# A transformer block with latent attention, Hyena convolution and routed experts

A Trainium2 kernel in raw Bass, and a series of changes to it. Each change is traced through the code, then its result is given.

The sync engine streams weight blocks from HBM into `ring`, six slots in SBUF, first for a fixed prefix, then in a loop of 4 turns for the gates, 8 output blocks and a loop of 16 turns for the experts. TensorE waits on `full` for a slot, multiplies into the eight PSUM banks `ps[0]` to `ps[7]`, and posts `used` with the last matmul that reads the slot. ScalarE and VectorE drain the banks into views of one SBUF buffer, `arena`, while GPSIMD issues the smaller loads and the stores of the modulation rows. Every order between engines comes from explicit semaphores, and the looped parts compute most of their wait targets from the loop index.

## The inputs

The reference program's inputs, by name, type and shape:

~~~text
x_prompt: float32 [1, 128, 2048]
x_sample: float32 [1, 256, 2048]
cache_kv_c: float32 [1, 1, 128, 256]
cache_k_rope: float32 [1, 1, 128, 64]
c: float32 [1, 2048]
c_ctx: float32 [2048]
w_ada: float32 [1, 2048, 12288]
b_ada: float32 [1, 12288]
w_in: float32 [1, 2048, 8000]
q_norm_g: float32 [1, 512]
kv_norm_g: float32 [1, 256]
w_uq: float32 [1, 512, 1536]
w_ukv: float32 [1, 256, 2048]
w_o_mla: float32 [1, 1024, 2048]
hy_short_w: float32 [1, 3, 3072]
hy_short_b: float32 [1, 3072]
hy_filt_w1: float32 [1, 33, 64]
hy_filt_b1: float32 [1, 64]
hy_filt_freq1: float32 [1, 64]
hy_filt_w2: float32 [1, 64, 64]
hy_filt_b2: float32 [1, 64]
hy_filt_freq2: float32 [1, 64]
hy_filt_w3: float32 [1, 64, 2048]
hy_filt_b3: float32 [1, 2048]
hy_skip: float32 [1, 1024]
w_o_hy: float32 [1, 1024, 2048]
w_out: float32 [1, 2048, 2048]
ln1_g: float32 [1, 2048]
ln1_b: float32 [1, 2048]
ln2_g: float32 [1, 2048]
ln2_b: float32 [1, 2048]
w_router: float32 [1, 2048, 16]
w_gate: float32 [1, 16, 2048, 1024]
w_up: float32 [1, 16, 2048, 1024]
w_down: float32 [1, 16, 1024, 2048]
~~~

## The kernel

This version passes the check below. Parts that the changes do not touch are left out, as marked.

~~~python
from contextlib import ExitStack
import math
import concourse.bass as bass
from concourse import mybir
F32 = mybir.dt.float32
ALU = mybir.AluOpType
ACT = mybir.ActivationFunctionType
AX_X = mybir.AxisListType.X
P = 128
D = 2048
LC, LS = 128, 256
NT = LC + LS
PAST = 128
KD = D // P
GROUPS = ((0, 0, LC), (1, LC, NT))
H, NOPE, ROPE, VH = 8, 128, 64, 128
QL, KVL = 512, 256
HY = 1024
NE, FF = 16, 1024
CAP_C, CAP_S = 2 * LC // NE, 2 * LS // NE
EPS = 1e-6
ALPHA = 2.0 ** 0.25
EMB, HID = 33, 64
SCALE = (NOPE + ROPE) ** -0.5
COL_KV, COL_KR, COL_HY = QL, QL + KVL, QL + KVL + ROPE
COL_GA = COL_HY + 3 * HY
COL_GB = COL_GA + D
TWO_PI_HI = 6.28125
TWO_PI_MID = 0.001934051513671875
TWO_PI_LO = 2.0 * math.pi - TWO_PI_HI - TWO_PI_MID
ROUND = 12582912.0
RING, SLOT = 6, 4096
# ... lines 33 to 45 left out
def build(nc, t, consts, outs, mods_dram):
    stream = prefix_stream()
    N_PRE = len(stream)
    N_OUT = N_PRE + 24
    N_EXP = N_OUT + 8
    y_prompt, y_sample, new_kv, new_kr = outs
    with ExitStack() as ctx:
        def sem(name):
            return ctx.enter_context(nc.semaphore(name))
        ring = ctx.enter_context(nc.sbuf_tensor("ring", [P, RING, SLOT], F32))
        arena = ctx.enter_context(nc.sbuf_tensor("arena", [P, 28600], F32))
        ps = [ctx.enter_context(nc.psum_tensor(f"ps{i}", [P, 512], F32)) for i in range(8)]
        def view(off, *dims, parts=P):
            n = math.prod(dims)
            ap = arena[0:parts, off:off + n]
            if len(dims) == 1:
                return ap
            names = "abcd"[:len(dims)]
            return ap.rearrange("p (%s) -> p %s" % (" ".join(names), " ".join(names)),
                                **{c: d for c, d in zip(names, dims)})
        A_HT, A_MG, A_ACC, A_R = 0, 6144, 12288, 18432
# ... lines 67 to 86 left out
        K_W = 546
# ... lines 88 to 118 left out
        Y = o + 1796
# ... lines 120 to 190 left out
        S = {n: sem(n) for n in names}
        def n_dmas(n):
            return 2 if N_PRE <= n < N_OUT and (n - N_PRE) % 3 == 2 else 1
# ... lines 194 to 200 left out
        for n in range(N_PRE, N_PRE + 6):
            per_turn[n % RING] += 16 * n_dmas(n)
        def slot(n, *dims):
            ap = ring[:, n % RING, 0:math.prod(dims)]
            names_ = "abcd"[:len(dims)]
            return ap.rearrange("p (%s) -> p %s" % (" ".join(names_), " ".join(names_)),
                                **{c: d for c, d in zip(names_, dims)})
        class Chain:
            def __init__(self, eng, s):
                self.eng, self.s, self.n, self.base = eng, s, 0, 0
            def inc(self, ins):
                self.n += 1
                ins.then_inc(self.s, 1)
            def wait(self):
                self.eng.wait_ge(self.s, self.base + self.n)
            def link(self, ins):
                self.inc(ins)
                self.wait()
        def through(eng, n):
            eng.wait_ge(used[n % RING], n // RING + 1)
        w_in_v = t["w_in"][0].rearrange("(k p) n -> p k n", p=P)
        w_ada_v = t["w_ada"][0].rearrange("(k p) n -> p k n", p=P)
# ... lines 223 to 233 left out
        def _(sp):
            for n, (kind, a, b) in enumerate(stream):
                if n >= RING:
                    sp.wait_ge(used[n % RING], n // RING)
                if kind == "ada":
                    dst, src = slot(n, 2, D), w_ada_v[:, 2 * b:2 * b + 2, a * D:(a + 1) * D]
                elif kind == "q":
                    dst, src = slot(n, KD, 256), w_in_v[:, :, a * 256:(a + 1) * 256]
                elif kind == "kv":
                    dst, src = slot(n, KD, KVL), w_in_v[:, :, COL_KV:COL_KR]
                elif kind == "kr":
                    dst, src = slot(n, KD, ROPE), w_in_v[:, :, COL_KR:COL_HY]
                elif kind == "uq":
                    dst, src = slot(n, 4, 768), w_uq_v[:, :, a * 768:(a + 1) * 768]
                elif kind == "ukv":
                    dst, src = slot(n, 2, D), w_ukv_v
                else:
                    c0 = hy_col(a, b)
                    dst, src = slot(n, KD, 256), w_in_v[:, :, c0:c0 + 256]
                sp.dma_start(dst, src).then_inc(full[n % RING], 16)
            with sp.Fori(0, 4) as i:
                for sub in range(2):
                    for j in range(3):
                        n = N_PRE + 3 * sub + j
                        s = n % RING
                        c0 = i * 512 + sub * 256 + (COL_GA, COL_GB, 0)[j]
                        sp.wait_ge(used[s], n // RING)
                        sp.wait_ge(used[s], n // RING + i)
                        if j < 2:
                            sp.dma_start(slot(n, KD, 256), w_in_v[:, :, bass.ds(c0, 256)]).then_inc(full[s], 16)
                        else:
                            for half, w in enumerate((w_oa_v, w_oh_v)):
                                sp.dma_start(slot(n, 2, 8, 256)[:, half], w[:, :, bass.ds(c0, 256)])\
                                  .then_inc(full[s], 16)
            for j in range(8):
                n = N_OUT + j
                sp.wait_ge(used[n % RING], n // RING)
                sp.dma_start(slot(n, KD, 256), w_out_v[:, :, j * 256:(j + 1) * 256]).then_inc(full[n % RING], 16)
            with sp.Fori(0, NE) as e:
                for j in range(12):
                    n = N_EXP + j
                    s = n % RING
                    sp.wait_ge(used[s], n // RING)
                    sp.wait_ge(used[s], n // RING + e * 2)
                    if j < 8:
                        w, k0 = (w_gate_v, w_up_v)[j // 4], 4 * (j % 4)
                        src = w[:, bass.ds(e, 1), k0:k0 + 4, :].rearrange("p e k n -> p (e k) n")
                        sp.dma_start(slot(n, 4, FF), src).then_inc(full[s], 16)
                    else:
                        k0 = 2 * (j - 8)
                        src = w_down_v[:, bass.ds(e, 1), k0:k0 + 2, :].rearrange("p e k n -> p (e k) n")
                        sp.dma_start(slot(n, 2, D), src).then_inc(full[s], 16)
            sp.wait_ge(S["out_ready"], 3)
            sp.dma_start(y_prompt[0], acc[:, 0, :]).then_inc(st_out, 16)
            sp.dma_start(y_sample[0].rearrange("(a p) n -> p a n", p=P), acc[:, 1:3, :]).then_inc(st_out, 16)
            sp.wait_ge(st_out, 32)
            sp.wait_ge(st_kv, 32)
            sp.wait_ge(st_mods, 128)
        @block.gpsimd
        def _(pool):
            def row(ap, parts):
                return ap.partition_broadcast(parts)
            pool.dma_start(kconst, consts["kconst"]).then_inc(ld_const, 16)
            pool.dma_start(c_rows[0:KD], t["c_ctx"].rearrange("(b p) -> b p", p=P)).then_inc(ld_c, 16)
# ... lines 298 to 309 left out
            def load_bada(m):
                for g in range(4):
                    c0 = m * D + g * 512
                    pool.dma_start(stage[32 * g:32 * g + 2, :], row(t["b_ada"][0, c0:c0 + 512], 2)).then_inc(ld_bada, 16)
            load_bada(0)
            pool.wait_ge(S["col_ps"], 1)
# ... lines 316 to 328 left out
            def store_mods(m):
                pool.wait_ge(S["ada_rows"], m + 1)
                for g in range(4):
                    pool.dma_start(mods_dram[m - 2, :, g * 512:(g + 1) * 512], stage[32 * g:32 * g + 2, :])\
                        .then_inc(st_mods, 16)
                pool.wait_ge(st_mods, 64 * (m - 1))
            store_mods(2)
            load_bada(3)
# ... lines 337 to 339 left out
            def load_w3(c, s):
                w = t["hy_filt_w3"][0].rearrange("h (d n) -> h d n", d=2)
                b = t["hy_filt_b3"].rearrange("o (d n) -> o d n", d=2)
                pool.dma_start(w3[0:HID], w[:, :, c * 512:(c + 1) * 512]).then_inc(s, 16)
                pool.dma_start(w3[HID:HID + 1], b[:, :, c * 512:(c + 1) * 512]).then_inc(s, 16)
# ... lines 345 to 349 left out
            store_mods(5)
            pool.wait_ge(S["hy_done"], 12)
            pool.dma_start(window, consts["window"][:, :, 0:512]).then_inc(ld_w3, 16)
            pool.wait_ge(S["kab_done"], 3)
            load_w3(1, ld_w3b)
            pool.dma_start(window, consts["window"][:, :, 512:1024]).then_inc(ld_w3b, 16)
            pool.wait_ge(S["mrg_done"], 16)
            pool.dma_start(acc[:, 0, :], t["x_prompt"][0]).then_inc(ld_x2, 16)
            pool.dma_start(acc[:, 1:3, :], t["x_sample"][0].rearrange("(a p) n -> p a n", p=P)).then_inc(ld_x2, 16)
            for g in range(2):
                pool.dma_start(gate1[:, g, :], row(mods_dram[0, g], P)).then_inc(ld_g1, 16)
            pool.dma_start(ln1[:, 0, :], row(t["ln1_g"][0], P)).then_inc(ld_ln1, 16)
            pool.dma_start(ln1[:, 1, :], row(t["ln1_b"][0], P)).then_inc(ld_ln1, 16)
            pool.dma_start(w_router, t["w_router"][0].rearrange("(k p) n -> p k n", p=P)).then_inc(ld_wr, 16)
            through(pool, N_OUT + 7)
            for j in range(2):
                pool.dma_start(mod_s[:, j, :], row(mods_dram[1 + j, 1], P)).then_inc(ld_mods, 16)
# ... lines 367 to 370 left out
            for half in range(2):
                for j, g in enumerate((1, 0)):
                    p0 = 64 * half + 32 * j
                    src = mods_dram[3, g, half * 1024:(half + 1) * 1024]
                    pool.dma_start(g2[p0:p0 + 32].rearrange("p a b -> p (a b)"), row(src, 32)).then_inc(ld_g2, 16)
            pool.wait_ge(S["lg_ps"], 3)
            pool.dma_start(ln2[:, 0, :], row(t["ln2_g"][0], P)).then_inc(ld_ln2, 16)
            pool.dma_start(ln2[:, 1, :], row(t["ln2_b"][0], P)).then_inc(ld_ln2, 16)
        @block.tensor
        def _(pe):
            def arrive(n):
                pe.wait_ge(full[n % RING], filled[n])
            def release(mm, n):
                mm.then_inc(used[n % RING], 1)
            def ada(n):
                _, m, k = stream[n]
                arrive(n)
                if k == 0 and m >= 2:
                    pe.wait_ge(S["ada_rows"], m - 1)
                if k == 0 and m >= 3:
                    pe.wait_ge(S["pT_done"], H)
                    pe.wait_ge(S["av_done"], H)
                w = slot(n, 2, D)
                for j in range(2):
                    for g in range(4):
                        mm = pe.matmul(ps[6 + m % 2][32 * g:32 * g + 2, :], condT[:, :, 2 * k + j],
                                       w[:, j, g * 512:(g + 1) * 512],
                                       start=(k == 0 and j == 0), stop=(k == 7 and j == 1))
                release(mm, n)
            def rows_to_columns(m):
                pe.wait_ge(S["ada_rows"], m + 1)
                if m:
                    pe.wait_ge(S["col_done"], m)
                for b in range(4):
                    for g in range(4):
                        mm = pe.matmul(ps[2 + g][:, 2 * b:2 * b + 2], stage[32 * g:32 * g + 2, b * P:(b + 1) * P],
                                       ident[32 * g:32 * g + 2, 32 * g:32 * g + 2], start=True, stop=True)
                mm.then_inc(S["col_ps"], 1)
            def attention(n):
                w = slot(n, 2, D)
                pe.wait_ge(S["uq_done"], 12)
                pe.wait_ge(ld_att, 80)
                for p0 in range(4):
                    pe.matmul(ps[p0][:, 0:LS], perm, qR[:, p0, LC:NT], start=True, stop=True)\
                        .then_inc(S["rot_ps"], 1)
                pe.wait_ge(S["ada_rows"], 3)
                for kb in range(4):
                    for half in range(2):
                        pe.transpose(ps[4 + half][:, kb * P:(kb + 1) * P],
                                     ckv[:, kb, half * P:(half + 1) * P], ident)
                    mm = pe.transpose(ps[6][:, kb * P:(kb + 1) * P], kr[:, kb, :], ident)
                mm.then_inc(S["kvT_ps"], 1)
# ... lines 423 to 434 left out
                def keys(h):
                    if h >= 1:
                        pe.wait_ge(S["kT_done"], h)
                    for k in range(2):
                        mm = pe.matmul(ps[0][:, :], w[:, k, h * 256:h * 256 + NOPE], kvT[:, k, :],
                                       start=(k == 0), stop=(k == 1))
                    if h == H - 1:
                        release(mm, n)
                    else:
                        mm.then_inc(S["kT_ps"], 1)
                def scores(h):
# ... lines 446 to 456 left out
                    mm.then_inc(S["sc_ps"], 1)
                def turn(h):
                    pe.wait_ge(S["prob_done"], h + 1)
                    if h >= 1:
# ... lines 461 to 470 left out
                def attend(h):
                    pe.wait_ge(S["pT_done"], h + 1)
                    if h >= 1:
                        pe.wait_ge(S["av_done"], h)
                    pT = probT[:, h % 2, :]
                    hc = slice(h * VH, (h + 1) * VH)
                    pe.matmul(ps[7][:, 0:LC], vals[:, 0, hc], pT[:, 0:P], start=True, stop=True)
                    for kb in range(3):
                        mm = pe.matmul(ps[7][:, LC:NT], vals[:, 1 + kb, hc],
                                       pT[:, P + kb * LS:P + (kb + 1) * LS], start=(kb == 0), stop=(kb == 2))
                    mm.then_inc(S["av_ps"], 1)
# ... lines 482 to 491 left out
            def hyena():
                pe.wait_ge(S["hy_done"], 12)
                pe.wait_ge(ld_dft, 16)
                pe.wait_ge(S["ada_rows"], 6)
                pe.wait_ge(S["ones_done"], 1)
                kp = kn = kf = 0
                for c in range(2):
# ... lines 499 to 507 left out
                    for lat in (1, 0):
# ... lines 509 to 545 left out
                        for b in range(4):
                            out = ps[3 + b][:, LC:NT] if lat else ps[3 + b][:, 0:LC]
                            for cs, src in enumerate((spP, spQ)):
                                for fb in range(nf):
                                    inv = i256[:, cs, fb, :] if lat else i128[:, cs, :]
                                    mm = pe.matmul(out, src[:, fb, b * P:(b + 1) * P], inv,
                                                   start=(cs == 0 and fb == 0), stop=(cs == 1 and fb == nf - 1))
                            if lat == 0 or b == 3:
                                mm.then_inc(S["yT_ps"], 1)
            def gates():
                pe.wait_ge(S["hyT_done"], 8)
                pe.wait_ge(S["av_done"], H)
                with pe.Fori(0, 4) as i:
                    for sub in range(2):
                        n = N_PRE + 3 * sub
                        for j2, bank0 in ((0, 0), (1, 2)):
                            m = n + j2
                            s = m % RING
                            pe.wait_ge(full[s], i * per_turn[s] + filled[m])
                            pe.wait_ge(S[("sig_a", "sig_b")[j2]], i * 2 + sub)
                            w = slot(m, KD, 256)
                            for j in range(2):
                                for k in range(KD):
                                    mm = pe.matmul(ps[bank0 + j][:, 0:NT], w[:, k, j * P:(j + 1) * P],
                                                   hT[:, k, :], start=(k == 0), stop=(k == KD - 1))
                            release(mm, m)
                        m = n + 2
                        s = m % RING
                        pe.wait_ge(full[s], i * per_turn[s] + filled[m])
                        pe.wait_ge(S["mrg_done"], i * 4 + 2 * sub)
                        w = slot(m, 2, 8, 256)
                        for half, src in enumerate((attT, x0T)):
                            for j in range(2):
                                for k in range(8):
                                    mm = pe.matmul(ps[4 + 2 * half + j][:, 0:NT],
                                                   w[:, half, k, j * P:(j + 1) * P], src[:, k, :],
                                                   start=(k == 0), stop=(k == 7))
                        release(mm, m)
            def output_projection():
                pe.wait_ge(S["mrg_done"], 16)
                for j in range(8):
                    n = N_OUT + j
                    arrive(n)
                    if j >= 2:
                        pe.wait_ge(S["wo_done"], 3 * (j - 1))
                    w = slot(n, KD, 256)
                    for tile in range(3):
                        for k in range(KD):
                            mm = pe.matmul(ps[3 * (j % 2) + tile][:, 0:256],
                                           mergedT[:, k, tile * P:(tile + 1) * P], w[:, k, :],
                                           start=(k == 0), stop=(k == KD - 1))
                    release(mm, n)
            def routing():
# ... lines 599 to 610 left out
                for tile in range(3):
                    pe.wait_ge(S["h2T_done"], 4 * (tile + 1))
                    for k in range(KD):
                        mm = pe.matmul(ps[6][:, tile * NE:(tile + 1) * NE], h2T[:, k, tile * P:(tile + 1) * P],
                                       w_router[:, k, :], start=(k == 0), stop=(k == KD - 1))
                    mm.then_inc(S["lg_ps"], 1)
                pe.wait_ge(S["aff_done"], 1)
                for tile in range(3):
                    mm = pe.transpose(ps[7][0:NE, tile * P:(tile + 1) * P], aff[:, tile, :], ident)
                mm.then_inc(S["affT_ps"], 1)
                pe.wait_ge(S["affT_done"], 1)
                for e in range(NE):
                    if e >= 4:
                        pe.wait_ge(S["br_used"], e - 3)
                    pe.matmul(ps[e % 4][:, 0:NT], ident[0:NE, e:e + 1].to_broadcast([NE, P]), affT,
                              start=True, stop=True).then_inc(S["br_ps"], 1)
            def experts():
                pe.wait_ge(S["br_used"], NE)
                with pe.Fori(0, NE) as e:
                    pe.wait_ge(S["pick_done"], e + 1)
                    pe.wait_ge(S["cb_used"], e * 12)
                    for k in range(KD):
                        out = ps[6 + k // 8][:, (k % 8) * 64:(k % 8) * 64 + 48]
                        blk = slice(k * P, (k + 1) * P)
                        pe.matmul(out[:, 0:CAP_S], h2[:, 1, blk], pick[:, 1, :], start=True, stop=False)
                        pe.matmul(out[:, 0:CAP_S], h2[:, 2, blk], pick[:, 2, :], start=False, stop=True)
                        mm = pe.matmul(out[:, CAP_S:48], h2[:, 0, blk], pick[:, 0, 0:CAP_C], start=True, stop=True)
                    mm.then_inc(S["xe_ps"], 1)
                    pe.wait_ge(S["give_done"], e + 1)
                    for tile in range(3):
                        mm = pe.transpose(ps[5][:, tile * P:(tile + 1) * P], give[:, tile, :], ident)
                    mm.then_inc(S["comb_ps"], 1)
                    pe.wait_ge(S["xe_d"], e + 1)
                    pe.wait_ge(S["xe_a"], e + 1)
                    for j in range(8):
                        n = N_EXP + j
                        s = n % RING
                        pe.wait_ge(full[s], e * 32 + exp_fill0[s] + 16 * (1 + j // RING))
                        w = slot(n, 4, FF)
                        for k4 in range(4):
                            k = 4 * (j % 4) + k4
                            for half in range(2):
                                mm = pe.matmul(ps[j // 4][64 * half:64 * half + 64, :], xe[:, k, :],
                                               w[:, k4, half * 512:(half + 1) * 512],
                                               start=(k == 0), stop=(k == KD - 1))
                        release(mm, n)
                    pe.wait_ge(S["hid_done"], e + 1)
                    for b in range(4):
                        mm = pe.transpose(ps[2][:, b * P:(b + 1) * P], hid[:, b * P:(b + 1) * P], ident)
                    mm.then_inc(S["hT_ps"], 1)
                    pe.wait_ge(S["hT_done"], e + 1)
                    for j in range(8, 12):
                        n = N_EXP + j
                        s = n % RING
                        pe.wait_ge(full[s], e * 32 + exp_fill0[s] + 16 * (1 + j // RING))
                        w = slot(n, 2, D)
                        for k2 in range(2):
                            k = 2 * (j - 8) + k2
                            for u in (0, 2, 1, 3):
                                half = u // 2
                                mm = pe.matmul(ps[3 + u % 2][64 * half:64 * half + 64, :],
                                               hidT[:, k % 4, 64 * (k // 4):64 * (k // 4) + 64],
                                               w[:, k2, u * 512:(u + 1) * 512],
                                               start=(k == 0), stop=(k == 7))
                        release(mm, n)
                    pe.wait_ge(S["comb_done"], e + 1)
                    pe.wait_ge(S["ye_done"], e + 1)
                    for q in range(12):
                        tile, u = q // 4, (0, 2, 1, 3)[q % 4]
                        r0 = 64 * (u // 2)
                        if q >= 3:
                            pe.wait_ge(S["cb_used"], e * 12 + q - 2)
                        pe.matmul(ps[5 + q % 3][:, :], comb[r0:r0 + 64, tile, :], ye[r0:r0 + 64, u % 2, :],
                                  start=True, stop=True).then_inc(S["cb_ps"], 1)
            pe.wait_ge(ld_const, 16)
            pe.wait_ge(S["silu_done"], 1)
            pe.transpose(ps[0][:, 0:32], c_rows, ident[0:32, 0:32]).then_inc(S["condT_ps"], 1)
            pe.wait_ge(ld_vec, 64)
# ... lines 689 to 695 left out
                                      acc[:, tile, b * P:(b + 1) * P], ident)
                mm.then_inc(S["xT_ps"], 1)
            pe.wait_ge(ld_filt, 112)
            pe.wait_ge(S["condT_done"], 1)
            pe.matmul(ps[0][0:HID, 0:NT], fw1, feats, start=True, stop=True).then_inc(S["filt_ps"], 1)
            for n in range(8):
                ada(n)
            pe.wait_ge(S["sin_done"], 1)
            pe.wait_ge(S["vec_done"], 1)
            pe.matmul(ps[1][0:HID, 0:NT], fw2, fh1, start=True, stop=True).then_inc(S["filt_ps"], 1)
            for n in range(8, 16):
                ada(n)
                if n == 9:
# ... lines 709 to 713 left out
            for n in range(16, N_PRE):
                kind, a, b = stream[n]
                if kind == "ada":
                    ada(n)
                    continue
                arrive(n)
                if kind == "q":
                    w = slot(n, KD, 256)
                    if a == 0:
                        pe.wait_ge(S["farg_done"], 2)
# ... lines 724 to 732 left out
                elif kind == "kv":
                    w = slot(n, KD, KVL)
                    pe.wait_ge(S["q_done"], 2)
                    pe.wait_ge(S["qsq_done"], 2)
                    for tile in range(3):
# ... lines 738 to 741 left out
                elif kind == "kr":
# ... lines 743 to 748 left out
                    release(mm, n)
                    pe.wait_ge(S["q_done"], 4)
                    pe.wait_ge(S["qsq_done"], 4)
                    for tile in range(3):
# ... lines 753 to 779 left out
                else:
# ... lines 781 to 784 left out
                    if hy_n >= 3:
                        pe.wait_ge(S["hy_done"], hy_n - 2)
                    w = slot(n, KD, 256)
                    for j in range(2):
                        for k in range(KD):
# ... lines 790 to 799 left out
        def _(act):
# ... lines 801 to 808 left out
            act.activation(hdn[0:HID, :], farg, ACT.Sin).then_inc(S["sin_done"], 1)
            act.wait_ge(S["col_done"], 2)
            for b in range(KD):
                act.activation(hT[:, b, 0:LC], hT[:, b, 0:LC], ACT.Identity, bias=modc[:, 0, 0, b:b + 1],
                               scale=modc[:, 1, 0, b:b + 1]).then_inc(S["mod_ctx"], 1)
            for a in range(2):
                for j in range(2):
                    act.wait_ge(S["q_done"], 2 * a + j + 1)
                    act.activation(qsq[:, 2 * a + j, :], ps[2 * a + j][:, 0:NT], ACT.Square)\
                       .then_inc(S["qsq_done"], 1)
            through(act, stream.index(("kr", 0, 0)))
            for tile, bank in enumerate((4, 5, 0)):
                ch.link(act.activation(kv_junk, ps[bank][:, 0:KVL], ACT.Square, accum_out=ss_kv[:, tile:tile + 1]))
            act.activation(kv_junk[:, 0:1], ss_kv[:, 0:1], ACT.Copy).then_inc(S["kv_sq"], 1)
# ... lines 823 to 826 left out
            for a in range(2):
                n = stream.index(("uq", a, 0))
                for j in range(6):
                    if j < 5:
                        act.wait_ge(S["uq_ps"], 5 * a + j + 1)
                    else:
                        through(act, n)
                    dst = qN[:, 4 * a + j, :] if j < 4 else qR[:, 2 * a + j - 4, :]
                    act.activation(dst, ps[j][:, 0:NT], ACT.Copy).then_inc(S["uq_done"], 1)
# ... lines 836 to 843 left out
            def keys_copy(h):
                if h == H - 1:
                    through(act, stream.index(("ukv", 0, 0)))
                else:
                    act.wait_ge(S["kT_ps"], h + 1)
                if h >= 2:
                    act.wait_ge(S["sc_ps"], h - 1)
                act.activation(kT[:, h % 2, :], ps[0][:, :], ACT.Copy).then_inc(S["kT_done"], 1)
            def exps(h):
                act.wait_ge(S["nb_done"], h + 1)
                if h >= 2:
                    act.wait_ge(S["pT_ps"], h - 1)
                b0, b1 = ps[1 + 2 * (h % 2)], ps[2 + 2 * (h % 2)]
                for tile, src, c0, c1 in ((0, b0[:, 0:P], 0, P), (1, b0[:, P:512], P, 512), (2, b1[:, 0:384], 512, 896)):
                    act.activation(prob[:, h % 2, c0:c1], src, ACT.Exp, bias=snb[:, h % 2, tile:tile + 1],
                                   scale=rq[:, tile:tile + 1], accum_out=srs[:, h % 2, tile:tile + 1])\
                       .then_inc(S["exp_done"], 1)
# ... lines 861 to 871 left out
            for n in range(16, N_PRE):
                kind, part, c = stream[n]
                if kind != "hy":
                    continue
                through(act, n)
                if part == 1 and c:
                    act.wait_ge(S["hy_done"], 3 * c - 1)
# ... lines 879 to 891 left out
                    banks = [ps[3], ps[4], ps[5], ps[6]] if lat else [ps[7], ps[0]]
                    nf = 2 if lat else 1
                    for fb in range(nf):
                        act.activation(kSr[:, fb, :], banks[fb][:, :], ACT.Copy)
                        ins = act.activation(kSs[:, fb, :], banks[nf + fb][:, :], ACT.Copy)
                    ins.then_inc(S["kf_done"], 1)
            with act.Fori(0, 4) as i:
                for sub in range(2):
                    for g in range(2):
                        m = N_PRE + 3 * sub + g
                        act.wait_ge(used[m % RING], m // RING + 1 + i)
                        if g == 0:
                            act.wait_ge(S["mrg_done"], i * 4 + 2 * sub)
                        for j in range(2):
                            ins = act.activation(sig[:, g, j, :], ps[2 * g + j][:, 0:NT], ACT.Sigmoid)
                        ins.then_inc(S[("sig_a", "sig_b")[g]], 1)
            for tile in range(3):
                act.wait_ge(S["var_done"], tile + 1)
                act.activation(rstd, rstd, ACT.Sqrt).then_inc(S["std_done"], 1)
                act.wait_ge(S["h2_done"], tile + 1)
                act.activation(acc[:, tile, :], acc[:, tile, :], ACT.Copy, scale=ALPHA).then_inc(S["x1_done"], 1)
            for tile in range(3):
                act.wait_ge(S["lmx_done"], tile + 1)
                act.activation(aff[:, tile, :], logits[:, tile * NE:(tile + 1) * NE], ACT.Exp,
                               bias=lsm[:, tile, 1:2], accum_out=lsm[:, tile, 2:3]).then_inc(S["lexp_done"], 1)
            with act.Fori(0, NE) as e:
                act.wait_ge(S["xe_ps"], e + 1)
                act.activation(xe[:, 8:16, 0:48], ps[7][:, :].rearrange("p (k c) -> p k c", c=64)[:, :, 0:48],
                               ACT.Copy).then_inc(S["xe_a"], 1)
                m = N_EXP + 3
                act.wait_ge(used[m % RING], m // RING + 1 + e * 2)
                act.activation(sil, ps[0][:, :], ACT.Silu).then_inc(S["sil_done"], 1)
            for tile in range(3):
# ... lines 925 to 927 left out
        def _(dve):
# ... lines 929 to 937 left out
            def filter_layer(n, bank):
                dve.wait_ge(S["filt_ps"], n + 1)
                dve.wait_ge(ld_filt, 112)
                if n:
                    dve.wait_ge(S["sin_done"], n)
                link(dve.tensor_scalar(farg, ps[bank][0:HID, 0:NT], fcol[0:HID, 2 * n:2 * n + 1],
                                       fcol[0:HID, 2 * n + 1:2 * n + 2], ALU.add, ALU.mult))
                link(dve.tensor_scalar(frnd, farg, 1.0 / (2.0 * math.pi), ROUND, ALU.mult, ALU.add))
                link(dve.tensor_scalar(frnd, frnd, ROUND, None, ALU.subtract))
                for part in (TWO_PI_HI, TWO_PI_MID, TWO_PI_LO):
                    link(dve.scalar_tensor_tensor(farg, frnd, -part, farg, ALU.mult, ALU.add))
                dve.tensor_scalar(farg, farg, 3.1415925, -3.1415925, ALU.min, ALU.max).then_inc(S["farg_done"], 1)
            def ada_rows(m):
                through(dve, stream.index(("ada", m, 7)))
                dve.wait_ge(ld_bada, 64 * (m + 1))
                for g in range(4):
                    rows = stage[32 * g:32 * g + 2, :]
                    ins = dve.scalar_tensor_tensor(rows, ps[6 + m % 2][32 * g:32 * g + 2, :],
                                                   1.0 if m in (1, 4) else 0.0, rows, ALU.add, ALU.add)
                ins.then_inc(S["ada_rows"], 1)
            def mod_columns(m):
                dve.wait_ge(S["col_ps"], m + 1)
                for g in range(4):
                    ins = dve.tensor_copy(modc[:, m, :, 4 * g:4 * g + 4],
                                          ps[2 + g][:, 0:8].rearrange("p (b c) -> p c b", c=2))
                ch.inc(ins)
                ch.wait()
                dve.sem_inc(S["col_done"], 1)
# ... lines 966 to 974 left out
            for a in range(2):
                through(dve, stream.index(("q", a, 0)))
                for j in range(2):
                    blk = 2 * a + j
                    dve.tensor_scalar(qc[:, blk, :], ps[blk][:, 0:NT], q_g[:, blk:blk + 1], None, ALU.mult)\
                       .then_inc(S["q_done"], 1)
            dve.wait_ge(S["kv_sq"], 1)
            dve.wait_ge(av, 3)
# ... lines 983 to 1019 left out
            def maxima(h):
                dve.wait_ge(S["sc_ps"], h + 1)
                b0, b1 = ps[1 + 2 * (h % 2)], ps[2 + 2 * (h % 2)]
                for tile, src in ((0, b0[:, 0:P]), (1, b0[:, P:512]), (2, b1[:, 0:384])):
                    ins = dve.tensor_reduce(smx[:, h % 2, tile:tile + 1], src, AX_X, ALU.max)
                link(ins)
                dve.scalar_tensor_tensor(snb[:, h % 2, :], smx[:, h % 2, :], -1.0, rq, ALU.mult, ALU.mult)\
                   .then_inc(S["nb_done"], 1)
# ... lines 1028 to 1067 left out
            for c in range(2):
# ... lines 1069 to 1120 left out
                for b in range(4):
# ... lines 1122 to 1124 left out
                        ins = dve.tensor_scalar(yt[:, a0:b0], ps[3 + b][:, a0:b0], rnorm[:, g, blk:blk + 1], None,
                                                ALU.mult)
                    link(ins)
                    link(dve.scalar_tensor_tensor(yt, zT[:, blk, :], skip[:, blk:blk + 1], yt, ALU.mult, ALU.add))
                    link(dve.tensor_tensor(x0T[:, blk, :], x0T[:, blk, :], yt, ALU.mult))
                    dve.sem_inc(S["hyT_done"], 1)
            per = 6
            ch.base, ch.n = ch.base + ch.n, 0
            base = ch.base
            with dve.Fori(0, 4) as i:
                ch.base = i * per + base
                for sub in range(2):
                    m = N_PRE + 3 * sub + 2
                    dve.wait_ge(used[m % RING], m // RING + 1 + i)
                    dve.wait_ge(S["sig_a"], i * 2 + sub + 1)
                    dve.wait_ge(S["sig_b"], i * 2 + sub + 1)
                    for j in range(2):
                        ch.inc(dve.tensor_tensor(gsum[:, j, :], ps[4 + j][:, 0:NT], sig[:, 0, j, :], ALU.mult))
                        link_ = dve.tensor_tensor(sig[:, 1, j, :], ps[6 + j][:, 0:NT], sig[:, 1, j, :], ALU.mult)
                    link(link_)
                    for j in range(2):
                        dst = mergedT[:, bass.ds(i * 4 + 2 * sub + j, 1), :].rearrange("p a b -> p (a b)")
                        dve.tensor_tensor(dst, gsum[:, j, :], sig[:, 1, j, :], ALU.add).then_inc(S["mrg_done"], 1)
                assert ch.n == 6
            ch.base, ch.n = base + 4 * per, 0
            for j in range(8):
                through(dve, N_OUT + j)
                if j == 0:
                    dve.wait_ge(ld_x2, 32)
# ... lines 1154 to 1160 left out
            def normalise(tile, n):
                for q in range(4):
                    ins = dve.bn_stats(stat[:, 6 * q:6 * q + 6], acc[:, tile, q * 512:(q + 1) * 512])
                link(ins)
                link(dve.bn_aggr(mv, stat))
                dve.tensor_scalar(rstd[:, 0:1], mv[:, 1:2], EPS, None, ALU.add).then_inc(S["var_done"], 1)
                dve.wait_ge(S["std_done"], n)
                link(dve.reciprocal(rstd[:, 0:1], rstd[:, 0:1]))
                link(dve.tensor_scalar(acc[:, tile, :], acc[:, tile, :], mv[:, 0:1], rstd[:, 0:1],
                                       ALU.subtract, ALU.mult))
# ... lines 1171 to 1198 left out
            dve.wait_ge(S["affT_ps"], 1)
            dve.tensor_copy(affT, ps[7][0:NE, 0:NT]).then_inc(S["affT_done"], 1)
            for e in range(NE):
                dve.wait_ge(S["br_ps"], e + 1)
# ... lines 1203 to 1228 left out
            def picks():
                link(dve.tensor_copy(cur, route[:, bass.ds(e, 1), :].rearrange("p a b -> p (a b)")))
                for tile, cap in ((0, CAP_C), (1, CAP_S), (2, CAP_S)):
                    ins = dve.tensor_scalar(pick[:, tile, 0:cap], iota[:, 0:cap], cur[:, tile:tile + 1], None,
                                            ALU.is_equal)
                ins.then_inc(S["pick_done"], 1)
                for r0 in (0, 64):
                    for tile, c0, cap in ((0, CAP_S, CAP_C), (1, 0, CAP_S), (2, 0, CAP_S)):
                        ins = dve.tensor_scalar(give[:, tile, r0 + c0:r0 + c0 + cap], iota[:, 0:cap],
                                                cur[:, tile:tile + 1], cur[:, 3 + tile:4 + tile],
                                                ALU.is_equal, ALU.mult)
                ins.then_inc(S["give_done"], 1)
            per = 1
            base = ch.base + ch.n
            with dve.Fori(0, NE) as e:
                ch.base, ch.n = e * per + base, 0
                picks()
                dve.wait_ge(S["xe_ps"], e + 1)
                dve.tensor_copy(xe[:, 0:8, 0:48], ps[6][:, :].rearrange("p (k c) -> p k c", c=64)[:, :, 0:48])\
                   .then_inc(S["xe_d"], 1)
                dve.wait_ge(S["comb_ps"], e + 1)
                dve.tensor_copy(comb.rearrange("p a b -> p (a b)"), ps[5][:, 0:NT]).then_inc(S["comb_done"], 1)
                m = N_EXP + 7
                dve.wait_ge(S["sil_done"], e + 1)
                dve.wait_ge(used[m % RING], m // RING + 1 + e * 2)
                dve.tensor_tensor(hid, ps[1][:, :], sil, ALU.mult).then_inc(S["hid_done"], 1)
                dve.wait_ge(S["hT_ps"], e + 1)
                dve.tensor_copy(hidT.rearrange("p a b -> p (a b)"), ps[2][:, :]).then_inc(S["hT_done"], 1)
                m = N_EXP + 11
                dve.wait_ge(used[m % RING], m // RING + 1 + e * 2)
                dve.wait_ge(ld_g2, 64)
                dve.tensor_tensor(ye[:, 0, :], ps[3][:, :], g2[:, 0, :], ALU.mult)
                dve.tensor_tensor(ye[:, 1, :], ps[4][:, :], g2[:, 1, :], ALU.mult).then_inc(S["ye_done"], 1)
                for q in range(12):
                    tile, u = q // 4, (0, 2, 1, 3)[q % 4]
                    dve.wait_ge(S["cb_ps"], e * 12 + q + 1)
                    out = acc[:, tile, u * 512:(u + 1) * 512]
                    dve.tensor_tensor(out, ps[5 + q % 3][:, :], out, ALU.add).then_inc(S["cb_used"], 1)
                assert ch.n == per
            ch.base, ch.n = base + NE * per, 0
            dve.wait_ge(S["cb_used"], 12 * NE)
            dve.wait_ge(ld_ln2, 32)
            for tile in range(3):
                normalise(tile, 4 + tile)
                link(dve.tensor_tensor(acc[:, tile, :], acc[:, tile, :], ln2[:, 0, :], ALU.mult))
                dve.tensor_tensor(acc[:, tile, :], acc[:, tile, :], ln2[:, 1, :], ALU.add)\
                   .then_inc(S["out_ready"], 1)
_INS = ["x_prompt", "x_sample", "cache_kv_c", "cache_k_rope", "c", "c_ctx", "w_ada", "b_ada", "w_in",
# ... lines 1277 to 1280 left out
_OUTS = [((1, 128, 2048), "float32"), ((1, 256, 2048), "float32"),
# ... lines 1282 to 1330 left out
def kernel(**inputs):
# ... lines 1332 to 1337 left out
    def declare(name, a, into):
        arrays[f"in_{name}_dram"] = a
        into[name] = nc.dram_tensor(f"in_{name}_dram", a.shape, _mybir.dt.from_np(a.dtype), kind="ExternalInput").ap()
# ... lines 1341 to 1344 left out
    outs = [nc.dram_tensor(f"out_{i}_dram", shape, _mybir.dt.from_np(_np.dtype(dtype)), kind="ExternalOutput").ap()
            for i, (shape, dtype) in enumerate(_OUTS)]
    mods_dram = nc.dram_tensor("mods_dram", (4, 2, D), F32, kind="Internal").ap()
# ... lines 1348 to 1351 left out
~~~

## The check

Each version is built for the chip and then run in the instruction-level simulator with its race detector on. The run must end, and the outputs must be finite and agree with the reference within bounds. A version can fail by a data race (a PSUM bank conflict among them), a semaphore race, a deadlock, NaN or inf, wrong values, a read of memory that it has not written, or a refusal by the build. The simulator fills memory that was never written with NaN and refuses most reads of bytes that still belong to an earlier tile.

## Change 1, to the kernel above

~~~diff
--- before.py
+++ after.py
@@ -812,8 +812,8 @@
                 act.activation(hT[:, b, 0:LC], hT[:, b, 0:LC], ACT.Identity, bias=modc[:, 0, 0, b:b + 1],
                                scale=modc[:, 1, 0, b:b + 1]).then_inc(S["mod_ctx"], 1)
             for a in range(2):
+                through(act, stream.index(("q", a, 0)))
                 for j in range(2):
-                    act.wait_ge(S["q_done"], 2 * a + j + 1)
                     act.activation(qsq[:, 2 * a + j, :], ps[2 * a + j][:, 0:NT], ACT.Square)\
                        .then_inc(S["qsq_done"], 1)
             through(act, stream.index(("kr", 0, 0)))
~~~

The change makes the ScalarE squares of the query blocks wait for the release of the `q` weight slot instead of for each `q_done`. Two things are to be checked: whether ScalarE may read `ps[2 * a + j]` with no order against the VectorE read that writes `qc`, and whether the `used` count awaited means that both blocks' matmuls have completed and `qsq` is free to write.

For each `a`, VectorE runs `through(dve, stream.index(("q", a, 0)))` and then reads `ps[blk][:, 0:NT]` into `qc` with `blk = 2 * a + j`. ScalarE now runs the same `through` on the same index and reads `ps[2 * a + j][:, 0:NT]` into `qsq`. One increment of `used`, posted by TensorE, wakes both engines. The deleted line awaited `q_done`, which VectorE's read increments on completion, and it put ScalarE's read second. The VectorE loop waits for nothing from ScalarE.

With `a = 0` and `j = 0` both engines read all 128 partitions of `ps[0]` with no order between them. The Trainium skill, in "PSUM — Partial Sum Buffer", states that two engines on one bank and quadrant at once collide, reads against reads included, and that colliding reads mostly return wrong data.

The second place is not where it breaks. VectorE already relies on that same count before reading both banks of an `a`, and each ScalarE step writes its own block `2 * a + j` of `qsq`. The race lies in the shared read of the bank.

Verdict: it fails with a data race.

Result: the version failed with a data race.

~~~text
PsumBankConflict: PSUM bank conflict (core 0): Activation READ(ps0) and the earlier DVE READ(ps0) both use PSUM bank 0, partitions 0-31, and nothing orders them: the earlier instruction is DVE instruction #65 and engine Activation is only synchronized with DVE instructions through #64. Two engines may not access one 2048-byte PSUM bank within the same 32-partition quadrant at the same time, reads included and whether or not their bytes overlap (here partitions 0-127 on DVE and 0-127 on Activation): the bank is one single-ported RAM per partition and the hardware does not arbitrate. On trn2 the NEFF runs to completion and NRT reports TRAINIUM_NC_ERROR_TYPE_PSUM_COLLISION (NRT_EXEC_COMPLETED_WITH_ERR, code 1004), a colliding read can return corrupted data and a colliding Activation or DVE write is mostly dropped; measured for every pairing of a PE write, an Activation read or write and a DVE read or write in one block, clean across quadrants and across banks. Order the two with a semaphore wait, or put them on different banks. (neuron-cc's scheduler fences such pairs, in a pass concourse does not run; Tile serializes the accesses to each PSUM bank.)
[cut]
~~~

## Change 2, to the kernel above

~~~diff
--- before.py
+++ after.py
@@ -288,7 +288,7 @@
             sp.dma_start(y_sample[0].rearrange("(a p) n -> p a n", p=P), acc[:, 1:3, :]).then_inc(st_out, 16)
             sp.wait_ge(st_out, 32)
             sp.wait_ge(st_kv, 32)
-            sp.wait_ge(st_mods, 128)
+            sp.wait_ge(st_mods, 256)
         @block.gpsimd
         def _(pool):
             def row(ap, parts):
@@ -353,7 +353,7 @@
             pool.wait_ge(S["kab_done"], 3)
             load_w3(1, ld_w3b)
             pool.dma_start(window, consts["window"][:, :, 512:1024]).then_inc(ld_w3b, 16)
-            pool.wait_ge(S["mrg_done"], 16)
+            pool.wait_ge(S["mrg_done"], 17)
             pool.dma_start(acc[:, 0, :], t["x_prompt"][0]).then_inc(ld_x2, 16)
             pool.dma_start(acc[:, 1:3, :], t["x_sample"][0].rearrange("(a p) n -> p a n", p=P)).then_inc(ld_x2, 16)
             for g in range(2):
@@ -562,7 +562,7 @@
                             m = n + j2
                             s = m % RING
                             pe.wait_ge(full[s], i * per_turn[s] + filled[m])
-                            pe.wait_ge(S[("sig_a", "sig_b")[j2]], i * 2 + sub)
+                            pe.wait_ge(S[("sig_a", "sig_b")[j2]], i * 2 + sub + 1)
                             w = slot(m, KD, 256)
                             for j in range(2):
                                 for k in range(KD):
@@ -679,7 +679,7 @@
                         tile, u = q // 4, (0, 2, 1, 3)[q % 4]
                         r0 = 64 * (u // 2)
                         if q >= 3:
-                            pe.wait_ge(S["cb_used"], e * 12 + q - 2)
+                            pe.wait_ge(S["cb_used"], e * 12 + q - 1)
                         pe.matmul(ps[5 + q % 3][:, :], comb[r0:r0 + 64, tile, :], ye[r0:r0 + 64, u % 2, :],
                                   start=True, stop=True).then_inc(S["cb_ps"], 1)
             pe.wait_ge(ld_const, 16)
@@ -699,6 +699,8 @@
             pe.wait_ge(S["condT_done"], 1)
             pe.matmul(ps[0][0:HID, 0:NT], fw1, feats, start=True, stop=True).then_inc(S["filt_ps"], 1)
             for n in range(8):
+                if n % 4 == 0:
+                    arrive(n + 3)
                 ada(n)
             pe.wait_ge(S["sin_done"], 1)
             pe.wait_ge(S["vec_done"], 1)
~~~

The change raises wait targets on `st_mods`, `mrg_done`, `sig_a`, `sig_b` and `cb_used`, and waits for weights up to three slots ahead in the first `ada` steps. Two things are to be checked: whether `sig_a` and `sig_b` can reach `i * 2 + sub + 1` before the `gates` matmuls that wait for them, and whether `mrg_done` reaches 17 for the GPSIMD queue's load of `acc`.

At `i = 0`, `sub = 0`, `j2 = 0` TensorE waits in `gates` for `sig_a` to reach 1. `sig_a` is incremented by the last sigmoid of ScalarE's `g == 0` step, and that step first runs `act.wait_ge(used[m % RING], m // RING + 1 + i)` with `m = N_PRE`. The last increment of that count is `release(mm, m)` for the same `m`, which rides on a matmul standing after TensorE's wait.

So TensorE holds at `sig_a` 0 against 1, the slot's `used` stays at `m // RING`, one short of ScalarE's target, and ScalarE never reaches the sigmoid. Neither can move, and the run deadlocks.

`mrg_done` is a second fault. VectorE adds 4 turns × 2 × 2 = 16, so GPSIMD's target of 17 is out of reach. It does harm only after sixteen merges, and the circle stands before the first. The targets on `st_mods` and `cb_used` and the early waits for weights can be met: `store_mods(5)` already awaits 256 on `st_mods`, `q - 1` evacuations follow matmuls already issued, and index 7 refills slot 1 after `ada(1)` releases it.

Verdict: it deadlocks.

Result: the version deadlocked.

~~~text
DeadlockException: Deadlock detected!
simulate(): machine quiescent with 40 timeline(s) still parked — deadlock:
  Core 0: ACT waits for PE, PE waits for ACT.
  The program has branches, so an instruction said to be still to come may never run.
  Core 0: ACT is stuck at I-3350 (RegisterAlu, just before kernel.py:908): slot_used1 (Sem107) is 11 and must be >= 12. PE I-2152 (Ma
~~~

## Change 3, to the kernel above

~~~diff
--- before.py
+++ after.py
@@ -273,7 +273,6 @@
                 for j in range(12):
                     n = N_EXP + j
                     s = n % RING
-                    sp.wait_ge(used[s], n // RING)
                     sp.wait_ge(used[s], n // RING + e * 2)
                     if j < 8:
                         w, k0 = (w_gate_v, w_up_v)[j // 4], 4 * (j % 4)
~~~

The change removes the fixed wait on `used[s]` in the expert-weight loop and leaves the wait whose target counts with `e`. Two things are to be checked: whether `used[s] >= n // RING + e * 2` names the slot's previous release for both of its fills in every iteration, and whether that register-valued wait alone orders the first iteration's DMAs behind the earlier readers of `ring`.

Each pass of the expert loop has 12 steps over 6 slots, so step `j` and step `j + 6` share a slot and their `n // RING` differ by 1. TensorE's `experts` calls `release(mm, n)` once per step, in `range(8)` and in `range(8, 12)`, which is two releases per slot and pass. Before pass `e` a slot has thus gained `2 * e` releases. For the first fill `n // RING + e * 2` names the last reader of the pass before. For the second fill the target is one higher and names step `j`'s own release in the same pass. Each release rides on the last matmul reading the slot, and matmuls complete in program order.

At `e = 0` the kept target is `n // RING + 0`, the number in the removed line. Earlier uses are counted in it: `N_OUT = N_PRE + 24` covers the gate loop's 4 turns of 6 slots, and the output blocks add 8 indices. The sync engine issues each DMA after this wait in its own program, so the first pass is held by the same count and later passes by larger ones.

Verdict: it passes the check.

Result: the version passed the check.
